# A change to a kernel

A Trainium2 kernel in Tile for eight cores. Each change is traced through the code before it is run; then its result is given, and at the end why.

## The inputs

From the reference program:

~~~python
D_MODEL = 1024
BATCH = 1
SEQ = 512
DEPTH = 2
CHUNK = 64
POOL_WIDTH = D_MODEL // 2
POOL_WINDOWS = (2, 4, 8, 16)
N_POOL_GROUPS = len(POOL_WINDOWS)
POOL_GROUP = POOL_WIDTH // N_POOL_GROUPS
SB_WIDTH = D_MODEL - POOL_WIDTH
SB_HEAD_DIM = 64
SB_HEADS = SB_WIDTH // SB_HEAD_DIM
Q_BLOCK = 128
IN_WIDTH = POOL_WIDTH + 3 * SB_WIDTH
D_FF = 2816
N_EXPERTS = 8
TOP_K = 2
EXPERT_FF = 2816
MOE_BLOCK = 256
N_DENSE = (DEPTH + 1) // 2
N_MOE = DEPTH // 2
DN_ALPHA = (2 * DEPTH) ** 0.25
DN_BETA = (8 * DEPTH) ** -0.25
LN_EPS = 1e-5
kernel_name = "hymba_pool_stickbreak_deepnorm_moe"
_drawn_inputs = setup_float32
def setup_float32(seed: int = 0) -> dict:
    key = jax.random.key(0)
    ks = jax.random.split(key, 24)
    f32 = jnp.float32
    nrm = lambda k, shape, s: jax.random.normal(k, shape, f32) * s
    x = jax.random.normal(ks[0], (BATCH, SEQ, D_MODEL), f32)
    ln_in_g = 1.0 + nrm(ks[1], (D_MODEL,), 0.02)
    ln_in_b = nrm(ks[2], (D_MODEL,), 0.02)
    w_in = nrm(ks[3], (DEPTH, D_MODEL, IN_WIDTH), D_MODEL ** -0.5)
    w_in = w_in.at[:, :, POOL_WIDTH + 2 * SB_WIDTH:].multiply(DN_BETA)
    pool_w = nrm(ks[4], (DEPTH, N_POOL_GROUPS, POOL_GROUP, POOL_GROUP), POOL_GROUP ** -0.5)
    pool_scale = 1.0 + nrm(ks[5], (DEPTH, POOL_WIDTH), 0.1)
    w_out = nrm(ks[6], (DEPTH, D_MODEL, D_MODEL), D_MODEL ** -0.5) * DN_BETA
    ln1_g = 1.0 + nrm(ks[7], (DEPTH, D_MODEL), 0.02)
    ln1_b = nrm(ks[8], (DEPTH, D_MODEL), 0.02)
    ffn_wg = nrm(ks[9], (N_DENSE, D_MODEL, D_FF), D_MODEL ** -0.5)
    ffn_wu = nrm(ks[10], (N_DENSE, D_MODEL, D_FF), D_MODEL ** -0.5)
    ffn_wd = nrm(ks[11], (N_DENSE, D_FF, D_MODEL), D_FF ** -0.5) * DN_BETA
    moe_router = nrm(ks[12], (N_MOE, D_MODEL, N_EXPERTS), D_MODEL ** -0.5)
    moe_wg = nrm(ks[13], (N_MOE, N_EXPERTS, D_MODEL, EXPERT_FF), D_MODEL ** -0.5)
    moe_wu = nrm(ks[14], (N_MOE, N_EXPERTS, D_MODEL, EXPERT_FF), D_MODEL ** -0.5)
    moe_wd = nrm(ks[15], (N_MOE, N_EXPERTS, EXPERT_FF, D_MODEL), EXPERT_FF ** -0.5) * DN_BETA
    ln2_g = 1.0 + nrm(ks[16], (DEPTH, D_MODEL), 0.02)
    ln2_b = nrm(ks[17], (DEPTH, D_MODEL), 0.02)
    return {"x": x, "ln_in_g": ln_in_g, "ln_in_b": ln_in_b, "w_in": w_in, "pool_w": pool_w,
            "pool_scale": pool_scale, "w_out": w_out, "ln1_g": ln1_g, "ln1_b": ln1_b,
            "ffn_wg": ffn_wg, "ffn_wu": ffn_wu, "ffn_wd": ffn_wd, "moe_router": moe_router,
            "moe_wg": moe_wg, "moe_wu": moe_wu, "moe_wd": moe_wd, "ln2_g": ln2_g, "ln2_b": ln2_b}
def setup_float32(seed=0):
    import zlib
    import numpy as np
    out = dict(_drawn_inputs(seed))
    spreads = {}
    factors = {}
    for name, (base, spread) in spreads.items():
        noise = np.random.default_rng([zlib.crc32(name.encode()), seed]).standard_normal(out[name].shape)
        drawn = base * np.exp(spread * noise) if base else spread * noise
        out[name] = __import__('jax').numpy.asarray(drawn.astype(out[name].dtype))
    for name, factor in factors.items():
        out[name] = (out[name] * factor).astype(out[name].dtype)
    return out
def setup_inputs():
    return {k: jnp.asarray(v).astype(jnp.bfloat16) for k, v in setup_float32(0).items()}
~~~

## The kernel

This version passes the check below. Parts that the changes do not touch are left out, as marked.

~~~python
import math
import contextlib
import numpy as np
import ml_dtypes
from concourse import mybir
import concourse.bass as bass
BF = mybir.dt.bfloat16
F32 = mybir.dt.float32
ACT = mybir.ActivationFunctionType
OP = mybir.AluOpType
AX = mybir.AxisListType
G = [list(range(8))]
SHARD = ("core_a", "core_b", "hbm")
ALPHA = math.sqrt(2.0)
EPS = 1e-5
C = 160
CAP = 160
NEG = -1.0e30
# ... lines 19 to 31 left out
def shared_consts():
    i = np.arange(128)
    ident = np.eye(128)
    negm = np.where(i[:, None] >= i[None, :], NEG, 0.0)
    negu = np.where(i[:, None] >= i[None, :], -1.0, 0.0)
    negones = -np.ones((128, 128))
    ones = np.ones((128, 128))
    ustrict = np.where(i[:, None] < i[None, :], 1.0, 0.0)
    slots = np.arange(C) + 1
    iota = np.broadcast_to(slots, (128, C))
    rep = np.concatenate([np.arange(128)] + [np.arange(128, C)] * 4) + 1
    iota2 = np.broadcast_to(rep, (128, rep.size))
# ... lines 44 to 50 stand in the diff
    for c in range(8):
        w = 2 ** (c // 2 + 1)
        d = i[None, :] - i[:, None]
        band = ((d >= 0) & (d < w)).astype(np.float64)
        cnt = np.minimum(i + 1, w)[None, :]
        b0 = band / cnt - np.eye(128)
# ... lines 57 to 69 stand in the diff
    V, S, P, T, SY = nc.vector, nc.scalar, nc.gpsimd, nc.tensor, nc.sync
    with contextlib.ExitStack() as es:
        cst = es.enter_context(tc.sbuf_pool(name="cst", bufs=1))
        sml = es.enter_context(tc.sbuf_pool(name="sml", bufs=1))
        exA = es.enter_context(tc.sbuf_pool(name="exA", bufs=3))
        wkes = contextlib.ExitStack()
        wk = wkes.enter_context(tc.sbuf_pool(name="wk", bufs=2))
        aes = contextlib.ExitStack()
        ap_ = aes.enter_context(tc.sbuf_pool(name="early", bufs=1, side="right"))
        exB = aes.enter_context(tc.sbuf_pool(name="exB", bufs=4, side="right"))
        ps = es.enter_context(tc.psum_pool(name="ps", bufs=7))
        pid = nc.partition_id()
        def bank(shape=(128, 512), dt=F32):
            return ps.tile(list(shape), dt, name="bank", tag="bank")
        def e8(shape, nm):
            return exA.tile(list(shape), BF, name=nm, tag="e8")
        def g8(shape, nm):
            return exB.tile(list(shape), BF, name=nm, tag="g8")
        def after(inst, on, sync=True):
# ... lines 89 to 92 left out
        sc_d = nc.inline_tensor(sc_np, name="shc")
        cc_d = nc.inline_tensor(cc_np, name="crc")
        NSC, NCC = sc_np.shape[1], cc_np.shape[2]
        xs = wk.tile([64, 1024], BF, name="xs", tag="b2", bufs=1)
        SY.dma_start(out=xs[:], in_=ins["x"][0])
# ... lines 98 to 100 left out
        S.dma_start(out=vrows[0:8, :], in_=rows(ins["ln_in_g"][:]))
        S.dma_start(out=vrows[8:16, :], in_=rows(ins["ln_in_b"][:]))
        shc = cst.tile([128, NSC], BF, name="shc")
        SY.dma_start(out=shc[:, 0:768], in_=sc_d[:, 0:768])
        ident = shc[:, 0:128]
        negm = shc[:, 128:256]
        negu = shc[:, 256:384]
        negones = shc[:, 384:512]
        ones = shc[:, 512:640]
        ustrict = shc[:, 640:768]
        iota = shc[:, 768:768 + C]
# ... lines 112 to 117 stand in the diff
            wqk.append(ap_.tile([128, 8, 128], BF, name=f"wqk{l}"))
            wuv.append(ap_.tile([128, 8, 128], BF, name=f"wuv{l}"))
        def load_win(l, on=None):
            a, b = wqk[l], wuv[l]
            for dst, c in ((a[:, :, 0:64], 512), (a[:, :, 64:128], 1024), (b[:, :, 0:64], 0), (b[:, :, 64:128], 1536)):
                i = SY.dma_start(out=dst, in_=w_in_v[l, :, :, bass.ds(pid * 64 + c, 64)])
                if on is not None:
                    after(i, on)
        load_win(0)
        crc = cst.tile([128, NCC], BF, name="crc")
        SY.dma_start(out=crc[:], in_=cc_d[bass.ds(pid, 1), :, :].rearrange("o p f -> p (o f)"))
# ... lines 129 to 136 stand in the diff
        wg0 = ap_.tile([128, 8, 352], BF, name="wg0")
        wu0 = ap_.tile([128, 8, 352], BF, name="wu0")
        wd0 = ap_.tile([128, 3, 8, 128], BF, name="wd0")
        rt = ap_.tile([128, 8, 8], BF, name="rt")
        wd_v = ins["ffn_wd"][0].rearrange("(r f) c -> f r c", r=8)
        MT = [(0, 128), (128, 128), (256, 96)]
        def load(on, dst, src):
            after(SY.dma_start(out=dst, in_=src), on)
        def load_wout(on, l):
            po = ap_.tile([128, 4, 128], BF, name=f"po{l}")
# ... lines 147 to 161 left out
        def load_late(on):
            load_win(1, on)
            for m, (o, n) in enumerate(MT):
# ... lines 165 to 169 left out
        for half in range(2):
            for k in range(8):
                chunks.append((wg, "moe_wg", k, half))
                if k < 5:
                    chunks.append((wu, "moe_wu", k, half))
        def load_expert(n, on):
            for _ in range(n):
                if not chunks:
                    return
                w, nm, k, half = chunks.pop(0)
                sl = slice(half * 1408, (half + 1) * 1408)
                i = SY.dma_start(out=w[k][:, sl], in_=ins[nm][0, 0, k * 128:(k + 1) * 128, sl])
# ... lines 182 to 185 left out
        S.preload_act_table_set("softplus")
        nh = cst.tile([128, 4], F32, name="nh")
        P.memset(nh[:], -0.5)
# ... lines 189 to 192 left out
        def warm(n, w=512):
            for _ in range(n):
                T.matmul(wbank[:, 0:w], lhsT=wz[:, 0:128], rhs=wz[:, 0:w], start=True, stop=True)
        VI = {"in_g": 0, "in_b": 1, "l1g0": 2, "l1g1": 3, "l1b0": 4, "l1b1": 5, "l2g0": 6, "l2b0": 7}
# ... lines 197 to 201 left out
        def vectors():
            b = bank((128, 72), BF)
            T.transpose(b[:], vrows[:], ident[0:72, 0:72])
            V.tensor_copy(vT[:], b[:])
            V.tensor_copy(vTf[:], vT[:])
            V.tensor_copy(vown[:], vTf[:, 0:64].rearrange("p (v k) -> p v k", k=8)[:, :, bass.ds(pid, 1)].rearrange("p v o -> p (v o)"))
            V.tensor_scalar(vowna[:], vown[:], ALPHA, None, OP.mult)
        def vcol(nm, k, f=False):
            c = VI[nm] * 8 + k
            return (vTf if f else vT)[:, c:c + 1]
        def send(cc, i, dst, src):
            inc = cc.remote_dma_broadcast_einops(dst, src, remote_sem=cc.sems[i], repeat="R p f -> S p R f")
            cc.wait_inc(cc.sems[i], inc, acquire=[dst])
            return cc.last_trigger
        def fold_pool_a(l):
            po, pp = stage[l]
            b = bank((128, 4, 128), BF)
            for g in range(4):
                T.transpose(b[:, g, :], pp[:, g, :], ident)
            ppT = wk.tile([128, 4, 128], BF, name="ppT", tag="ppT", bufs=1)
            for g in range(4):
                S.activation(ppT[:, g, :], b[:, g, :], ACT.Copy, scale=vTf[:, 64 + l * 4 + g:65 + l * 4 + g])
            return ppT
        def fold_pool_b(l, ppT):
            po, pp = stage[l]
            for q in range(2):
                b = bank((64, 4, 128))
# ... lines 229 to 231 left out
                (S.copy if l else V.tensor_copy)(weff[l][0:64, 4 * q:4 * q + 4, 0:128], b[:])
        def gb_cols(nm, gn, bn):
            t = cst.tile([128, 8, 2], BF, name=nm)
# ... lines 235 to 237 left out
        def corr_cols(ws, gbc, n):
            tiles = [(i, min(o, n - 128)) for i in range(len(ws)) for o in range(0, n, 128)]
            b = bank((128, len(tiles), 2))
            for q, (i, o) in enumerate(tiles):
                for k in range(8):
                    T.matmul(b[:, q, :], lhsT=ws[i][:, k, o:o + 128], rhs=gbc[:, k, :], start=(q == 0 and k == 0), stop=(k == 7), skip_group_check=True)
# ... lines 244 to 246 left out
        def corr_rows(nm, nw, n, col, tiles):
            c = cst.tile([2, nw, n], BF, name=f"cr{nm}")
            for i in range(nw):
                b = bank((2, n))
                for q, (j, o) in enumerate(tiles):
                    if j == i:
                        T.matmul(b[:, o:o + 128], lhsT=col[:, q, :], rhs=ident, start=True, stop=True)
                S.copy(c[:, i, :], b[:])
            corr[nm] = c
        def stats_of(r, cc, i, dst):
            sq = wk.tile([128, 256], BF, name="sq")
            V.tensor_tensor(sq[:], r, r, OP.mult)
            b = bank((128, 2, 2))
            for u in range(2):
                for j, s_ in enumerate((r, sq[:])):
                    T.matmul(b[:, u, j:j + 1], lhsT=s_[:, u * 128:(u + 1) * 128], rhs=ones[:, 0:1], start=True, stop=True)
            so = wk.tile([128, 4], F32, name="so")
            V.tensor_scalar(so[:], b[:].rearrange("p u j -> p (u j)"), 1.0 / 1024, None, OP.mult)
            return send(cc, i, dst, so[:])
        class Stats:
            def cols(self, sta, nm):
                s4 = wk.tile([128, 2, 2], F32, name="s4")
                V.tensor_reduce(s4[:].rearrange("p u j -> p (u j)"), sta.rearrange("p s f -> p f s"), AX.X, OP.add)
                c = wk.tile([128, 2], F32, name="c5")
                mu, var = s4[:, :, 0], c[:]
                V.tensor_tensor(var, mu, mu, OP.mult)
                V.scalar_tensor_tensor(var, s4[:, :, 1], EPS, var, OP.add, OP.subtract)
                V.tensor_scalar(var, var, EPS, None, OP.max)
                rsk = sml.tile([128, 2], F32, name=f"rsk{nm}")
                P.tensor_tensor(rsk[:], var, nh[:, 0:2], OP.pow)
                rw = wk.tile([128, 2, 5], BF, name="rw")
                V.tensor_copy(rw[:, :, 0], mu)
                V.tensor_tensor(rw[:, :, 1], var, rsk[:], OP.mult)
                V.tensor_copy(rw[:, :, 2], rsk[:])
                V.tensor_tensor(rw[:, :, 3], rsk[:], rw[:, :, 2], OP.subtract)
                V.tensor_tensor(rw[:, :, 4], mu, rsk[:], OP.mult)
                self.rs, self.rw, self.nm = rsk, rw, nm
                return self
            def rows_(self):
                b = bank((5, 256))
                for u in range(2):
                    T.matmul(b[:, u * 128:(u + 1) * 128], lhsT=self.rw[:, u, :], rhs=ident, start=True, stop=True)
                self.rows = sml.tile([5, 256], BF, name=f"rows{self.nm}")
                V.tensor_copy(self.rows[:], b[:])
            def rep_(self):
                b = bank((128, 2, 256))
                T.matmul(b[:, 0, :], lhsT=selrs, rhs=self.rows[:], start=True, stop=True)
                T.matmul(b[:, 1, :], lhsT=selmm, rhs=self.rows[:], start=True, stop=True)
                self.rep = wk.tile([128, 2, 256], F32, name="rep", bufs=2)
                S.copy(self.rep[:], b[:])
        def own_normed(r, st, gi, bi):
            t1 = wk.tile([128, 256], F32, name="t1", bufs=1)
            h = wk.tile([128, 256], BF, name="hown", bufs=2)
            V.tensor_tensor(t1[:], r, st.rep[:, 0, :], OP.mult)
            V.tensor_tensor(t1[:], t1[:], st.rep[:, 1, :], OP.subtract)
            V.tensor_scalar(h[:], t1[:], vowna[:, VI[gi]:VI[gi] + 1], vowna[:, VI[bi]:VI[bi] + 1], OP.mult, OP.add)
            return h
        class Mixer:
# ... lines 305 to 327 left out
            def qk_out(self, h):
                hs, b = slice(h * 256, (h + 1) * 256), self.bq[h]
                if self.l == 1:
                    st = self.st[h]
# ... lines 332 to 348 left out
            def uv_out(self, h):
                b = self.bu[h]
                if self.l == 1:
                    st = self.st[h]
# ... lines 353 to 383 left out
                at = wk.tile([128, 512], BF, name="at", bufs=2)
# ... lines 385 to 394 left out
            def pool(self):
# ... lines 396 to 402 left out
                inc = self.cc.remote_dma_broadcast_einops(dst, src, remote_sem=self.cc.sems[0], repeat="R p h f -> S p h R f")
                self.cc.wait_inc(self.cc.sems[0], inc, acquire=[dst])
# ... lines 405 to 409 left out
        with tc.collective(replica_groups=G, shared_outs=[xT[:], ya[:], ra[:], sta[0][:], sta[1][:]], sems=9) as cc:
            warm(WARM[0])
            stt = wk.tile([64, 2, 6], F32, name="stt", bufs=1)
            mv = wk.tile([64, 2], F32, name="mv", bufs=1)
            ve = wk.tile([64, 1], F32, name="ve", bufs=1)
            rs = wk.tile([64, 1], F32, name="rs", bufs=1)
# ... lines 416 to 424 left out
            V.tensor_scalar(xs[:], xs[:], mv[:, 0:1], rs[:], OP.subtract, OP.mult)
            xo = wk.tile([128, 8, 64], BF, name="xo", tag="ppT", bufs=1)
            for q in range(2):
                b = bank((128, 4, 64), BF)
                for i in range(4):
                    k = 4 * q + i
                    T.transpose(b[:, i, :], xs[:, k * 128:(k + 1) * 128], ident[0:64, 0:64])
                for i in range(4):
                    k = 4 * q + i
                    if i % 2 == 0:
                        S.activation(xo[:, k, :], b[:, i, :], ACT.Identity, bias=vT0[:, 8 + k:9 + k], scale=vT0[:, k:k + 1])
                    else:
                        V.tensor_scalar(xo[:, k, :], b[:, i, :], vT0[:, k:k + 1], vT0[:, 8 + k:9 + k], OP.mult, OP.add)
                trx = send(cc, 7 + q, xT[:, :, 4 * q:4 * q + 4, :].rearrange("p r k t -> p r (k t)"), xo[:, 4 * q:4 * q + 4, :].rearrange("p k t -> p (k t)"))
            load_early(trx)
            warm(WARM[1])
            mx = Mixer(0, xT, None, cc, ya)
# ... lines 442 to 462 left out
            S.preload_act_table_set("silu_and_others")
            ppT = fold_pool_a(0)
            def own_x(h):
                return xT[:, 4 * h:4 * h + 4, bass.ds(pid, 1), :].rearrange("p r o t -> p (r o) t")
            pre = []
            for h in range(2):
                q = wk.tile([128, 256], BF, name="pre")
                V.tensor_scalar(q[:].rearrange("p (r t) -> p r t", r=4), own_x(h), vowna[:, 2:3], None, OP.mult)
                pre.append(q)
# ... lines 472 to 476 left out
            for h in range(2):
                b = bank((128, 256))
                for r in range(8):
                    T.matmul(b[:], lhsT=weff[0][:, r, 0:128], rhs=ya[:, h, r, :], start=(r == 0), stop=(r == 7))
                wob.append(b)
            for h in range(2):
                b = wob[h]
                rg_ = wk.tile([128, 256], BF, name="rsc")
                V.scalar_tensor_tensor(rg_[:], b[:], vown[:, 2:3], pre[h][:], OP.mult, OP.add)
                send(cc, 3 + 2 * h, ra[:, h], rg_[:])
                V.scalar_tensor_tensor(r0[h][:].rearrange("p (r t) -> p r t", r=4), own_x(h), ALPHA, b[:].rearrange("p (r t) -> p r t", r=4), OP.mult, OP.add)
                trst = stats_of(r0[h][:], cc, 4 + 2 * h, sta[h][:])
# ... lines 489 to 494 left out
        with tc.collective(replica_groups=G, shared_outs=[gt[0][:], gt[1][:], gt[2][:], rb_[:], stb[0][:], stb[1][:]], sems=10) as cc:
            lst = [Stats(), Stats()]
            bs = {}
            def ffn_mm(h, m, i):
                o, n = MT[m]
                if i == 0:
                    bs[h, m] = bank((128, 2, 256))
                b = bs[h, m]
                for k in range(8):
                    T.matmul(b[0:n, i, :], lhsT=(wg0, wu0)[i][:, k, o:o + n], rhs=ra[:, h, k, :], start=(k == 0 and i == 0), stop=False, skip_group_check=True)
            tgs = {}
            def ffn_corr(h, m):
                o, n = MT[m]
                b = bs[h, m]
                for i in range(2):
                    T.matmul(b[0:n, i, :], lhsT=corr["gu"][:, i, o:o + n], rhs=lst[h].rows[0:2, :], start=False, stop=True, skip_group_check=True)
                tg = tgs[h, m] = wk.tile([128, 2, 256], BF, name="tg")
                V.tensor_tensor(tg[0:n], b[0:n], lst[h].rep[0:n, 0:1, :].broadcast_to([n, 2, 256]), OP.mult)
                sg = wk.tile([128, 256], BF, name="sg")
                S.activation(sg[0:n, :], tg[0:n, 0, :], ACT.Silu)
                return sg
            def ffn_out(h, m, sg):
                o, n = MT[m]
                G_ = wk.tile([128, 256], BF, name="G")
                V.tensor_tensor(G_[0:n, :], sg[0:n, :], tgs[h, m][0:n, 1, :], OP.mult)
                return send(cc, 3 * h + m, gt[m][0:n, h], G_[0:n, :])
# ... lines 521 to 550 left out
            S.preload_act_table_set("softplus")
            hg, hown, wdb = [], [], []
            for h in range(2):
                hown.append(own_normed(r0[h][:], lst[h], "l1g0", "l1b0"))
                q = wk.tile([128, 256], BF, name="pre")
                V.tensor_scalar(q[:], hown[h][:], vown[:, 6:7], None, OP.mult)
                hg.append(q)
            wdb = {}
            def down(h, m):
                o, n = MT[m]
                if m == 0:
                    wdb[h] = bank((128, 256))
                for r in range(8):
                    T.matmul(wdb[h][:], lhsT=wd0[0:n, m, r, :], rhs=gt[m][0:n, h, r, :], start=(m == 0 and r == 0), stop=(m == 2 and r == 7))
            def down_out(h):
                rg_ = wk.tile([128, 256], BF, name="rsc")
                V.scalar_tensor_tensor(rg_[:], wdb[h][:], vown[:, 6:7], hg[h][:], OP.mult, OP.add)
                send(cc, 6 + 2 * h, rb_[:, h], rg_[:])
                V.tensor_tensor(r1[h][:], wdb[h][:], hown[h][:], OP.add)
# ... lines 570 to 574 left out
            stats_of(r1[0][:], cc, 7, stb[0][:])
            down(1, 2)
            down_out(1)
            trst = stats_of(r1[1][:], cc, 9, stb[1][:])
            c2 = corr_cols((wqk[1], wuv[1]), gb2, 128)
            ppT = fold_pool_a(1)
            corr_rows("qkuv", 2, 128, *c2)
            fold_pool_b(1, ppT)
        rg = ap_.tile([128, 8, 8], BF, name="rg")
        rbt = ap_.tile([128, 8, 8], BF, name="rbt")
        gbR = cst.tile([128, 2, 8], F32, name="gbR")
        idR = cst.tile([128, 137], BF, name="idR")
        wTs = {}
        def router_a():
# ... lines 589 to 595 stand in the diff
                b = bank((128, 8))
# ... lines 597 to 602 stand in the diff
                b = bank((128, 4, 128), BF)
                for r in range(4):
                    T.transpose(b[:, r, :], weff[1][:, 4 * q + r, 0:128], ident)
                S.copy(wT[:, 4 * q:4 * q + 4, :], b[:])
            return wT
        def ext_b(wT):
            b = bank((128, 8, 16))
            for r in range(8):
                T.matmul(b[:, r, 0:9], lhsT=wT[:, r, :], rhs=idR[:, 128:137], start=True, stop=True)
            S.copy(weff[1][:, :, 128:137], b[:, :, 0:9])
        ya = e8((128, 2, 8, 256), "ya")
        rM = e8((128, 2, 8, 256), "rM")
        stM = [sml.tile([128, 8, 20], F32, name=f"stM{h}", bufs=1) for h in range(2)]
        lst = [Stats(), Stats()]
        with tc.collective(replica_groups=G, shared_outs=[ya[:], rM[:], stM[0][:], stM[1][:]], sems=7) as cc:
            mx = Mixer(1, rb_, lst, cc, ya)
            lst[0].cols(stb[0][:], "b0")
# ... lines 620 to 626 left out
            lst[1].cols(stb[1][:], "b1")
            mx.scores(0, 0)
            lst[1].rows_()
            mx.uv_out(0)
            router_a()
            wT = ext_a()
            lst[1].rep_()
            load_expert(10, f1)
            mx.qk_out(1)
            mx.uv_out(1)
# ... lines 637 to 645 stand in the diff
            mx.expo(0, 0)
            mx.y_out(0)
            mx.expo(1, 0)
            mx.expo(1, 1)
            mx.y_out(1)
            S.preload_act_table_set("silu_and_others")
            hown.append(own_normed(r1[1][:], lst[1], "l2g0", "l2b0"))
            wob = []
            for h in range(2):
                b = bank((128, 2, 137))
                for u in range(2):
                    T.matmul(b[:, u, :], lhsT=hown[h][:, u * 128:(u + 1) * 128], rhs=idR[:], start=(u == 0), stop=False, skip_group_check=True)
                wob.append(b)
            for h in range(2):
                b = wob[h]
                for u in range(2):
                    for r in range(8):
                        T.matmul(b[:, u, :], lhsT=ya[:, h, r, u * 128:(u + 1) * 128], rhs=weff[1][:, r, :], start=False, stop=(r == 7), skip_group_check=True)
# ... lines 664 to 667 left out
                for u in range(2):
                    S.activation(junk[:], b[:, u, 0:128], ACT.Square, accum_out=sto[:, u, 9:10])
                V.tensor_copy(sto[:, :, 0:9], b[:, :, 128:137])
                send(cc, 3 + 2 * h, rM[:, h], rtm[:].rearrange("p t f -> p (t f)"))
                trm = send(cc, 4 + 2 * h, stM[h][:], sto[:].rearrange("p t f -> p (t f)"))
# ... lines 673 to 677 left out
        gb = late.tile([64, 4, 1024], BF, name="gb")
        for i, nm in enumerate(("ln1_g", "ln1_b", "ln2_g", "ln2_b")):
            after(SY.dma_start(out=gb[:, i, :], in_=ins[nm][1:2, :].broadcast_to([64, 1024])), trm)
        load_expert(32, trm)
        wd = [late.tile([128, 2, 1024], BF, name=f"wd_{k}") for k in range(11)]
        for k in range(11):
            i = SY.dma_start(out=wd[k][:], in_=ins["moe_wd"][0, 0, k * 256:(k + 1) * 256, :].rearrange("(j p) d -> p j d", p=128))
            after(i, trm)
        st = sml.tile([128, 4, 10], F32, name="st", bufs=1)
        for h in range(2):
# ... lines 688 to 726 stand in the diff
        gate = mo.tile([128, 4], F32, name="gate", bufs=1)
        S.activation(gate[:], d2[:], ACT.Tanh, scale=0.5)
        pos = mo.tile([128, 4], F32, name="pos", bufs=1)
        V.scalar_tensor_tensor(pos[:], b[:], 1.0, mb[:], OP.add, OP.mult)
# ... lines 731 to 764 stand in the diff
                for k in range(8):
                    T.matmul(b[:, i, :], lhsT=wt[k][:, j * 128:(j + 1) * 128], rhs=hs[:, k, :], start=(k == 0), stop=(k == 7))
# ... lines 767 to 785 stand in the diff
            P2 = mo.tile([128, 4, C], BF, name="P2", tag="Pm", bufs=1)
            G2 = mo.tile([128, 4, 256], BF, name="G2", tag="Pg", bufs=1)
            for t in range(4):
                V.tensor_scalar(P2[:, t, 0:128], iota[:, 0:128], p2[:, t:t + 1], None, OP.is_equal)
                V.tensor_scalar(G2[:, t, 0:128], iota[:, 0:128], p2[:, t:t + 1], gate[:, t:t + 1], OP.is_equal, OP.mult)
            T2 = mo.tile([128, 8, C], BF, name="T2", tag="hs", bufs=1)
            b = bank((128, 4, 128), BF)
            for t in range(4):
                T.transpose(b[:, t, :], G2[:, t, 0:128], ident)
            V.tensor_copy(T2[:, 0:4, 0:128].rearrange("q t (s p) -> q s t p", p=16), b[:].rearrange("q a b -> q (a b)").rearrange("q (s t p) -> q s t p", s=8, t=4))
            A = e8((128, 32, 128), "ovA")
            for k in range(8):
                b = bank((128, 128))
                for t in range(4):
                    T.matmul(b[:], lhsT=xh[:, t, k * 128:(k + 1) * 128], rhs=P2[:, t, 0:128], start=(t == 0), stop=(t == 3))
                V.tensor_scalar(A[:, 22 + k, :], b[:], vcol("l1g1", k, True), vcol("l1b1", k, True), OP.mult, OP.add)
            for j in range(22):
                b = bank((128, 2, 128))
                for i, wt in enumerate((wg, wu)):
                    for k in range(8):
                        T.matmul(b[:, i, :], lhsT=wt[k][:, j * 128:(j + 1) * 128], rhs=A[:, 22 + k, :], start=(k == 0), stop=(k == 7))
                sg = mo.tile([128, C], BF, name="sge", bufs=3)
                S.activation(sg[:, 0:128], b[:, 0, :], ACT.Silu)
                V.tensor_tensor(A[:, j, :], b[:, 1, :], sg[:, 0:128], OP.mult)
            for h in range(2):
                sl = slice(h * 512, (h + 1) * 512)
                b = bank()
                for j in range(22):
                    T.matmul(b[:], lhsT=A[:, j, :], rhs=wd[j // 2][:, j % 2, sl], start=(j == 0), stop=(j == 21))
                y2 = mo.tile([128, 2, 512], BF, name="y2", tag="ysb", bufs=2)
                S.copy(y2[:, 0, :], b[:])
                s2 = mo.tile([128, 4, 512], BF, name="s2", tag="sc", bufs=1)
                for t in range(4):
                    b = bank()
                    T.matmul(b[:], lhsT=T2[:, t, 0:128], rhs=y2[:, 0, :], start=True, stop=True)
                    V.tensor_copy(s2[:, t, :], b[:])
                r2 = e8((64, 8, 512), "ovr")
                with tc.collective(replica_groups=G, shared_outs=[r2[:]], sems=1) as cc:
                    inc = cc.remote_dma_broadcast_einops(r2[:], s2[:], remote_sem=cc.sems[0], rearrange="R (S p) t d -> S (t p) R d", sizes={"p": 16})
                    cc.wait_inc(cc.sems[0], inc, acquire=[r2[:]])
                b = bank((64, 512))
                for r in range(8):
# ... lines 828 to 898 stand in the diff
            for blk in range(-(-(512 - CAP) // 128)):
                overflow(blk)
            rest()
~~~

## The check

Each version is built for the chip and then run in the instruction-level simulator with its race detector on. The run must end, and the outputs must be finite and agree with the reference within bounds. A version can fail by a data race, a semaphore race, a deadlock, NaN or inf, wrong values, a read of memory that it has not written, or a refusal by the build. The simulator fills memory that was never written with NaN and refuses most reads of bytes that still belong to an earlier tile. Tile gives a tile its slot at its first write; tiles of one tag take their slots in the order in which the code first writes them, while other ready work may be reordered; a deadlock over slots is found when the kernel is built.

## Change 1, to the kernel above

~~~diff
--- before.py
+++ after.py
@@ -44,7 +44,11 @@
     rep = np.zeros((128, 256))
     rep[2:4, 0:128] = 1.0
     rep[4, 128:256] = 1.0
-    return np.concatenate([ident, negm, negu, negones, ones, ustrict, iota, iota2, rep], axis=1).astype(bf16)
+    rsel = np.zeros((128, 4, 64))
+    for q in range(128):
+        for t in range(4):
+            rsel[q, t, t * 16 + q % 16] = 1.0
+    return np.concatenate([ident, negm, negu, negones, ones, ustrict, iota, iota2, rep, rsel.reshape(128, 256)], axis=1).astype(bf16)
 def core_consts():
     i = np.arange(128)
     out = []
@@ -57,13 +61,9 @@
         b1 = band / w - np.eye(128)
         d2 = d + 128
         boff = ((d2 >= 0) & (d2 < w)).astype(np.float64) / w
-        sel = np.zeros((128, 4, 64))
-        for q in range(64):
-            tok = 64 * c + q
-            sel[tok % 128, tok // 128, q] = 1.0
-        oneh = np.zeros((128, 8))
-        oneh[:, c] = 1.0
-        out.append(np.concatenate([b0, b1, boff, sel.reshape(128, 256), oneh], axis=1))
+        sel = np.zeros((128, 64))
+        sel[(64 * c + np.arange(64)) % 128, np.arange(64)] = 1.0
+        out.append(np.concatenate([b0, b1, boff, sel], axis=1))
     return np.stack(out).astype(bf16)
 def kernel(tc, ins, outs):
     nc = tc.nc
@@ -112,6 +112,7 @@
         iota2 = shc[:, 768 + C:768 + C + 256]
         selrs = shc[0:5, 1024 + C:1152 + C]
         selmm = shc[0:5, 1152 + C:1280 + C]
+        rsel = shc[:, 1280 + C:1536 + C].rearrange("p (t m) -> p t m", t=4)
         w_in_v = ins["w_in"].rearrange("l (k p) c -> l p k c", p=128)
         wqk, wuv = [], []
         for l in range(2):
@@ -129,8 +130,7 @@
         band0 = crc[:, 0:128]
         band1 = crc[:, 128:256]
         bandx = crc[:, 256:384]
-        sel = crc[:, 384:640].rearrange("p (t q) -> p t q", t=4)
-        oneh = crc[:, 640:648]
+        sel = crc[:, 384:448]
         SY.dma_start(out=shc[:, 768:NSC], in_=sc_d[:, 768:NSC])
         weff = [ap_.tile([128, 8, 137], BF, name=f"weff{l}") for l in range(2)]
         stage = {}
@@ -589,7 +589,6 @@
             V.tensor_tensor(rg[:], rt[:], vT[:, 24:32].unsqueeze(2).broadcast_to([128, 8, 8]), OP.mult)
             V.tensor_tensor(rbt[:], rt[:], vT[:, 40:48].unsqueeze(2).broadcast_to([128, 8, 8]), OP.mult)
             V.tensor_copy(idR[:, 0:128], ident)
-            V.tensor_copy(idR[:, 128:136], rg[:, bass.ds(pid, 1), :].rearrange("p o e -> p (o e)"))
             V.memset(idR[:, 136:137], 1.0)
         def router_b():
             for i, src in enumerate((rg, rbt)):
@@ -597,6 +596,7 @@
                 for k in range(8):
                     T.matmul(b[:], lhsT=ones, rhs=src[:, k, :], start=(k == 0), stop=(k == 7))
                 V.tensor_copy(gbR[:, i, :], b[:])
+            V.scalar_tensor_tensor(idR[:, 128:136], gbR[:, 0, :], -1.0 / 1024, rg[:, bass.ds(pid, 1), :].rearrange("p o e -> p (o e)"), OP.mult, OP.add)
         def ext_a():
             wT = wk.tile([128, 8, 128], BF, name="wT", tag="b2", bufs=1)
             for q in range(2):
@@ -637,9 +637,9 @@
             mx.suffix(0, 0)
             mx.scores(1, 0)
             mx.scores(1, 1)
+            router_b()
             ext_b(wT)
             mx.pool()
-            router_b()
             hown = [own_normed(r1[0][:], lst[0], "l2g0", "l2b0")]
             mx.suffix(1, 0)
             mx.suffix(1, 1)
@@ -688,39 +688,33 @@
             V.tensor_reduce(st[:, 2 * h:2 * h + 2, :].rearrange("p t f -> p (t f)"), stM[h][:].rearrange("p s f -> p f s"), AX.X, OP.add)
         wkes.close()
         mo = es.enter_context(tc.sbuf_pool(name="mo", bufs=1, reuse_waits="tile"))
-        mu = mo.tile([128, 4], F32, name="mu4", bufs=1)
-        V.tensor_scalar(mu[:], st[:, :, 8], 1.0 / 1024, None, OP.mult)
         va = mo.tile([128, 4], F32, name="va4", bufs=1)
-        V.tensor_tensor(va[:], mu[:], mu[:], OP.mult)
-        V.scalar_tensor_tensor(va[:], st[:, :, 9], 1.0 / 1024, va[:], OP.mult, OP.subtract)
+        V.scalar_tensor_tensor(va[:], st[:, :, 8], -1.0 / 1024 ** 2, st[:, :, 8], OP.mult, OP.mult)
+        V.scalar_tensor_tensor(va[:], st[:, :, 9], 1.0 / 1024, va[:], OP.mult, OP.add)
         V.tensor_scalar(va[:], va[:], 0.0, EPS, OP.max, OP.add)
         rs = mo.tile([128, 4], F32, name="rs4", bufs=1)
         P.tensor_tensor(rs[:], va[:], nh[:], OP.pow)
-        nmr = mo.tile([128, 4], F32, name="nmr", bufs=1)
-        V.scalar_tensor_tensor(nmr[:], mu[:], -1.0, rs[:], OP.mult, OP.mult)
-        xh = e8((128, 4, 1024), "xh")
-        for t in range(4):
-            S.activation(xh[:, t, :].rearrange("p (s c) -> p s c", s=8), rM[:, t // 2, :, (t % 2) * 128:(t % 2 + 1) * 128], ACT.Identity, bias=nmr[:, t:t + 1], scale=rs[:, t:t + 1])
+        mu = mo.tile([128, 4], F32, name="mu4", bufs=1)
+        V.tensor_scalar(mu[:], st[:, :, 8], 1.0 / 1024, None, OP.mult)
+        nmu = mo.tile([128, 4], BF, name="nmu", bufs=1)
+        V.tensor_scalar(nmu[:], st[:, :, 8], -1.0 / 1024, None, OP.mult)
         lg = mo.tile([128, 4, 8], F32, name="lg", bufs=1)
-        tm = mo.tile([128, 4, 8], F32, name="tm", bufs=1)
         def bt(ap):
             return ap.unsqueeze(2).broadcast_to([128, 4, 8])
-        def be(ap):
-            return ap.unsqueeze(1).broadcast_to([128, 4, 8])
-        V.tensor_tensor(tm[:], bt(mu[:]), be(gbR[:, 0, :]), OP.mult)
-        V.tensor_tensor(lg[:], st[:, :, 0:8], tm[:], OP.subtract)
-        V.tensor_tensor(lg[:], lg[:], bt(rs[:]), OP.mult)
-        V.tensor_tensor(lg[:], lg[:], be(gbR[:, 1, :]), OP.add)
+        for t in range(4):
+            V.scalar_tensor_tensor(lg[:, t, :], st[:, t, 0:8], rs[:, t:t + 1], gbR[:, 1, :], OP.mult, OP.add)
         m8 = mo.tile([128, 4, 8], F32, name="m8", bufs=1)
         for t in range(4):
             V.max(m8[:, t, :], lg[:, t, :])
         lo = lg[:, :, bass.ds(pid, 1)].rearrange("p t o -> p (t o)")
         mb = mo.tile([128, 4], BF, name="mb2", bufs=1)
         V.tensor_tensor(mb[:], lo, m8[:, :, 1], OP.is_ge)
+        warm(18)
         b = bank((128, 4))
         T.matmul(b[:], lhsT=ustrict, rhs=mb[:], start=True, stop=False, skip_group_check=True)
         for t in range(3):
             T.matmul(b[:, t + 1:4], lhsT=ones, rhs=mb[:, t:t + 1].broadcast_to([128, 3 - t]), start=False, stop=(t == 2), skip_group_check=True)
+        warm(4)
         d2 = mo.tile([128, 4], F32, name="d2", bufs=1)
         V.tensor_tensor(d2[:], m8[:, :, 1], m8[:, :, 0], OP.add)
         V.scalar_tensor_tensor(d2[:], lo, 2.0, d2[:], OP.mult, OP.subtract)
@@ -731,34 +725,65 @@
         Pm = mo.tile([128, 4, C], BF, name="Pm", tag="Pm", bufs=1)
         Pg = mo.tile([128, 4, 256], BF, name="Pg", tag="Pg", bufs=1)
         for t in range(4):
-            V.tensor_scalar(Pm[:, t, :], iota, pos[:, t:t + 1], None, OP.is_equal)
+            V.tensor_scalar(Pm[:, t, :], iota, pos[:, t:t + 1], rs[:, t:t + 1], OP.is_equal, OP.mult)
+        mrow = mo.tile([1, C], BF, name="mrow", bufs=1)
+        hs = mo.tile([128, 8, C], BF, name="hs", tag="hs", bufs=1)
+        def raw(k, t):
+            return rM[:, t // 2, k, (t % 2) * 128:(t % 2 + 1) * 128]
+        hb = [bank((128, 3, C)) for _ in range(3)]
+        for t in range(4):
+            for k in range(3):
+                T.matmul(hb[0][:, k, :], lhsT=raw(k, t), rhs=Pm[:, t, :], start=(k == 0 and t == 0), stop=False, skip_group_check=True)
+        b = bank((1, C))
+        for t in range(4):
+            T.matmul(b[:], lhsT=nmu[:, t:t + 1], rhs=Pm[:, t, :], start=(t == 0), stop=(t == 3))
+        V.tensor_copy(mrow[:], b[:])
+        for k in range(8):
+            o = hb[k // 3][:, k % 3, :]
+            if k >= 3:
+                for t in range(4):
+                    T.matmul(o, lhsT=raw(k, t), rhs=Pm[:, t, :], start=(k % 3 == 0 and t == 0), stop=False, skip_group_check=True)
+            if k in (5, 7):
+                for q in ((0, 1, 2, 3, 4, 5) if k == 5 else (6, 7)):
+                    T.matmul(hb[q // 3][:, q % 3, :], lhsT=ones[0:1, :], rhs=mrow[:], start=False, stop=True, skip_group_check=True)
+                    if q // 3 == 1:
+                        S.activation(hs[:, q, :], hb[q // 3][:, q % 3, :], ACT.Identity, bias=vcol("l1b1", q, True), scale=vcol("l1g1", q, True))
+                    else:
+                        V.tensor_scalar(hs[:, q, :], hb[q // 3][:, q % 3, :], vcol("l1g1", q, True), vcol("l1b1", q, True), OP.mult, OP.add)
+        GE = mo.tile([128, 22, C], BF, name="GE", tag="GE", bufs=1)
+        xh = e8((128, 4, 1024), "xh")
+        hx = mo.tile([128, 2, 512], BF, name="hx", tag="ysb", bufs=2)
         hr = mo.tile([64, 1024], BF, name="hr", bufs=1)
-        hrb = []
-        for h in range(2):
-            b = bank((64, 512))
+        nmr = mo.tile([128, 4], F32, name="nmr", bufs=1)
+        PT = mo.tile([128, 2, 4, 128], BF, name="PT", bufs=1)
+        need = mo.tile([1, 1], mybir.dt.int32, name="need", bufs=1)
+        def slots_needed():
+            mk = mo.tile([128, 4, 8], BF, name="mk", bufs=1)
+            V.tensor_tensor(mk[:], lg[:], bt(m8[:, :, 1]), OP.is_ge)
+            b = bank((1, 8))
             for t in range(4):
-                T.matmul(b[:], lhsT=sel[:, t, :], rhs=xh[:, t, h * 512:(h + 1) * 512], start=(t == 0), stop=(t == 3))
-            hrb.append(b)
-        hs = mo.tile([128, 8, C], BF, name="hs", tag="hs", bufs=1)
-        for k in range(8):
-            b = bank((128, C))
+                T.matmul(b[:], lhsT=ones[:, 0:1], rhs=mk[:, t, :], start=(t == 0), stop=(t == 3))
+            V.tensor_reduce(need[:], b[:], AX.X, OP.max)
+        def gate_matrix():
+            V.tensor_scalar(gate[:], gate[:], 0.5, 0.5, OP.mult, OP.add)
+            V.scalar_tensor_tensor(nmr[:], mu[:], -1.0, rs[:], OP.mult, OP.mult)
             for t in range(4):
-                T.matmul(b[:], lhsT=xh[:, t, k * 128:(k + 1) * 128], rhs=Pm[:, t, :], start=(t == 0), stop=(t == 3))
-            if k % 2 == 0:
-                S.activation(hs[:, k, :], b[:], ACT.Identity, bias=vcol("l1b1", k, True), scale=vcol("l1g1", k, True))
-            else:
-                V.tensor_scalar(hs[:, k, :], b[:], vcol("l1g1", k, True), vcol("l1b1", k, True), OP.mult, OP.add)
-        mk = mo.tile([128, 4, 8], BF, name="mk", bufs=1)
-        V.tensor_tensor(mk[:], lg[:], bt(m8[:, :, 1]), OP.is_ge)
-        b = bank((1, 8))
-        for t in range(4):
-            T.matmul(b[:], lhsT=ones[:, 0:1], rhs=mk[:, t, :], start=(t == 0), stop=(t == 3))
-        need = mo.tile([1, 1], mybir.dt.int32, name="need", bufs=1)
-        V.tensor_reduce(need[:], b[:], AX.X, OP.max)
-        V.tensor_scalar(gate[:], gate[:], 0.5, 0.5, OP.mult, OP.add)
-        for t in range(4):
-            V.tensor_scalar(Pg[:, t, :], iota2, pos[:, t:t + 1], gate[:, t:t + 1], OP.is_equal, OP.mult)
-        GE = mo.tile([128, 22, C], BF, name="GE", bufs=1)
+                V.tensor_scalar(Pg[:, t, :], iota2, pos[:, t:t + 1], gate[:, t:t + 1], OP.is_equal, OP.mult)
+        def normed(t, o):
+            S.activation(xh[:, t, o * 512:(o + 1) * 512].rearrange("p (s c) -> p s c", s=4), rM[:, t // 2, 4 * o:4 * o + 4, (t % 2) * 128:(t % 2 + 1) * 128], ACT.Identity, bias=nmr[:, t:t + 1], scale=rs[:, t:t + 1])
+        def residual():
+            V.tensor_copy(hx[:].rearrange("p c d -> p (c d)"), xh[:, bass.ds(pid // 2, 1), :].rearrange("p o d -> p (o d)"))
+            for o in range(0, 1024, 512):
+                b = bank((64, 512))
+                T.matmul(b[:], lhsT=sel, rhs=hx[:, o // 512, :], start=True, stop=True)
+                V.tensor_tensor(hr[:, o:o + 512], b[:], gb[:, 0, o:o + 512], OP.mult)
+            V.tensor_tensor(hr[:], hr[:], gb[:, 1, :], OP.add)
+            V.tensor_scalar(hr[:], hr[:], ALPHA, None, OP.mult)
+        def gate_matrix_t(k):
+            b = bank((128, 512), BF)
+            for t in range(4):
+                T.transpose(b[:, t * 128:(t + 1) * 128], Pg[:, t, k * 128:(k + 1) * 128], ident)
+            V.tensor_copy(PT[:, k].rearrange("q t (s p) -> q s t p", p=16), b[:].rearrange("q (s t p) -> q s t p", s=8, t=4))
         for j in range(22):
             b = bank((128, 2, C))
             for i, wt in enumerate((wg, wu)):
@@ -767,19 +792,18 @@
             sg = mo.tile([128, C], BF, name="sge", bufs=3)
             S.activation(sg[:], b[:, 0, :], ACT.Silu)
             V.tensor_tensor(GE[:, j, :], b[:, 1, :], sg[:], OP.mult)
-            if j == 8:
+            if j == 0:
+                gate_matrix()
+            if j == 1:
+                slots_needed()
+            if 2 <= j < 10:
+                normed((j - 2) // 2, j % 2)
+            if j == 11:
                 many = nc.values_load(need[0:1, 0:1], min_val=0, max_val=512)
-        for h in range(2):
-            tmp = mo.tile([64, 512], BF, name="tmpr")
-            V.tensor_tensor(tmp[:], hrb[h][:], gb[:, 0, h * 512:(h + 1) * 512], OP.mult)
-            V.tensor_tensor(tmp[:], tmp[:], gb[:, 1, h * 512:(h + 1) * 512], OP.add)
-            V.tensor_scalar(hr[:, h * 512:(h + 1) * 512], tmp[:], ALPHA, None, OP.mult)
-        PT = mo.tile([128, 2, 4, 128], BF, name="PT", bufs=1)
-        for k in range(2):
-            b = bank((128, 512), BF)
-            for t in range(4):
-                T.transpose(b[:, t * 128:(t + 1) * 128], Pg[:, t, k * 128:(k + 1) * 128], ident)
-            V.tensor_copy(PT[:, k].rearrange("q t (s p) -> q s t p", p=16), b[:].rearrange("q (s t p) -> q s t p", s=8, t=4))
+            if j in (12, 13):
+                gate_matrix_t(j - 12)
+            if j == 15:
+                residual()
         def overflow(blk):
             p2 = mo.tile([128, 4], F32, name="p2", tag="pos2", bufs=1)
             V.tensor_scalar(p2[:], pos[:], float(-(CAP + 128 * blk)), None, OP.add)
@@ -828,71 +852,105 @@
                     T.matmul(b[:], lhsT=ident[0:64, 0:64], rhs=r2[:, r, :], start=(r == 0), stop=(r == 7))
                 V.tensor_tensor(hr[:, sl], hr[:, sl], b[:], OP.add)
         def rest():
-            stt = mo.tile([64, 2, 6], F32, name="sttf", bufs=1)
-            ys, rcs, fin_b = {}, {}, []
-            def down0(h):
-                b = ys[h, 0] = bank()
-                for j in range(22):
-                    T.matmul(b[:], lhsT=GE[:, j, 0:128], rhs=wd[j // 2][:, j % 2, h * 512:(h + 1) * 512], start=(j == 0), stop=(j == 21))
+            pieces = [(0, 512), (512, 256), (768, 256)]
+            stt = mo.tile([64, 3, 6], F32, name="sttf", bufs=1)
+            rc = e8((128, 4, 1024), "rc")
+            rcs = [rc[:].rearrange("p t d -> p (t d)")[:, 4 * o:4 * (o + n)].rearrange("p (t d) -> p t d", t=4) for o, n in pieces]
+            fa = [e8((64, 8, 512), f"fa{h}") for h in range(2)]
+            fas = [fa[0][:]] + [fa[1][:].rearrange("p r d -> p (r d)")[:, 2048 * q:2048 * (q + 1)].rearrange("p (r d) -> p r d", r=8) for q in range(2)]
+            fin = mo.tile([64, 1024], BF, name="fin", bufs=1)
+            ysb = [mo.tile([128, 2, 512], BF, name="ysb", tag="ysb", bufs=2) for _ in range(2)]
+            y0, fb, fg, scs = {}, {}, {}, {}
+            fgt = mo.tile([128, 8, C], BF, name="fgt", tag="hs", bufs=1)
+            def down0(q, lo=0, hi=22):
+                o, n = pieces[q]
+                if lo == 0:
+                    y0[q] = bank((128, n))
+                for j in range(lo, hi):
+                    T.matmul(y0[q][:], lhsT=GE[:, j, 0:128], rhs=wd[j // 2][:, j % 2, o:o + n], start=(j == 0), stop=(j == 21))
             def down1(h):
-                b = ys[h, 1] = bank()
+                b = bank()
                 for j in range(22):
                     q = j % 4
                     T.matmul(b[32 * q:32 * q + 32, :], lhsT=GE[:, j, 128:C], rhs=wd[j // 2][:, j % 2, h * 512:(h + 1) * 512], start=(j < 4), stop=(j >= 18), skip_group_check=True)
-            def y_copy(h):
-                ysb = ys[h] = mo.tile([128, 2, 512], BF, name="ysb", tag="ysb", bufs=2)
-                V.tensor_copy(ysb[:, 0, :], ys[h, 0][:])
-                S.copy(ysb[:, 1, :], ys[h, 1][:])
-            def scatter(cc, h):
-                sc = mo.tile([128, 4, 512], BF, name="sc", tag="sc", bufs=1)
+                S.copy(ysb[h][:, 1, :], b[:])
+            def y_copy(q):
+                o, n = pieces[q]
+                V.tensor_copy(ysb[o // 512][:, 0, o % 512:o % 512 + n], y0[q][:])
+            def scatter(cc, q):
+                o, n = pieces[q]
+                h, p = o // 512, o % 512
+                if q < 2:
+                    scs[0] = mo.tile([128, 4, 512], BF, name="sc", tag="sc", bufs=1)
+                sc = scs[0] if q == 0 else scs[0][:].rearrange("p (a t) d -> p a (t d)", a=2)[:, q - 1].rearrange("p (t d) -> p t d", t=4)
+                per = 512 // n
+                for g in range(4 // per):
+                    b = bank((128, per, n))
+                    for k in (1, 0):
+                        for i in range(per):
+                            T.matmul(b[:, i, :], lhsT=PT[:, k, g * per + i, :], rhs=ysb[h][:, k, p:p + n], start=(k == 1 and i == 0), stop=(k == 0), skip_group_check=True)
+                    if g % 2 == 0:
+                        S.copy(sc[:, g * per:(g + 1) * per, :], b[:])
+                    else:
+                        V.tensor_copy(sc[:, g * per:(g + 1) * per, :], b[:])
+                inc = cc.remote_dma_broadcast_einops(rcs[q], sc[:] if q == 0 else sc, remote_sem=cc.sems[q], rearrange="R (S p) t d -> S (R p) t d", sizes={"p": 16})
+                cc.wait_inc(cc.sems[q], inc, acquire=[rcs[q]])
+            def total(q):
+                o, n = pieces[q]
+                f = fb[q] = bank((64, n))
+                T.matmul(f[:], lhsT=ident[0:64, 0:64], rhs=hr[:, o:o + n], start=True, stop=False)
                 for t in range(4):
-                    b = bank()
-                    for k in range(2):
-                        T.matmul(b[:], lhsT=PT[:, k, t, :], rhs=ys[h][:, k, :], start=(k == 0), stop=(k == 1))
-                    if t % 2 == 0:
-                        S.copy(sc[:, t, :], b[:])
+                    T.matmul(f[:], lhsT=rsel[:, t, :], rhs=rcs[q][:, t, :], start=False, stop=(t == 3))
+                V.bn_stats(stt[:, q, :], f[:])
+                if q < 2:
+                    times_g(q)
+            def times_g(q):
+                o, n = pieces[q]
+                fg[q] = fgt[0:64].rearrange("p k c -> p (k c)")[:, o:o + n]
+                V.tensor_tensor(fg[q], fb[q][:], gb[:, 2, o:o + n], OP.mult)
+            with tc.collective(replica_groups=G, shared_outs=[rc[:], fa[0][:], fa[1][:]], sems=6) as cc:
+                down0(0)
+                y_copy(0)
+                down1(0)
+                down1(1)
+                scatter(cc, 0)
+                down0(1)
+                y_copy(1)
+                down0(2, 0, 11)
+                scatter(cc, 1)
+                down0(2, 11, 22)
+                y_copy(2)
+                scatter(cc, 2)
+                total(0)
+                total(1)
+                warm(6)
+                total(2)
+                mv = mo.tile([64, 2], F32, name="mvf", bufs=1)
+                V.bn_aggr(mv[:], stt[:].rearrange("p a b -> p (a b)"))
+                ve = mo.tile([64, 1], F32, name="vef", bufs=1)
+                V.tensor_scalar(ve[:], mv[:, 1:2], EPS, None, OP.add)
+                rsf = mo.tile([64, 1], F32, name="rsf", bufs=1)
+                P.tensor_tensor(rsf[:], ve[:], nh[0:64, 0:1], OP.pow)
+                times_g(2)
+                nm = mo.tile([64, 1], F32, name="nmf", bufs=1)
+                V.scalar_tensor_tensor(nm[:], mv[:, 0:1], -1.0, rsf[:], OP.mult, OP.mult)
+                vb = mo.tile([128, 4, 256], BF, name="vb", tag="Pg", bufs=1)
+                vb = vb[0:64].rearrange("p t d -> p (t d)")
+                for q, (o, n) in enumerate(pieces):
+                    sl = slice(o, o + n)
+                    if q == 0:
+                        V.tensor_scalar(vb[:, sl], gb[:, 2, sl], nm[:], None, OP.mult)
                     else:
-                        V.tensor_copy(sc[:, t, :], b[:])
-                inc = cc.remote_dma_broadcast_einops(rcs[h][:], sc[:], remote_sem=cc.sems[h], rearrange="R (S p) t d -> S (t p) R d", sizes={"p": 16})
-                cc.wait_inc(cc.sems[h], inc, acquire=[rcs[h][:]])
-            def gather_sum(h):
-                f = bank((64, 512))
-                T.matmul(f[:], lhsT=ident[0:64, 0:64], rhs=hr[:, h * 512:(h + 1) * 512], start=True, stop=False)
-                for r in range(8):
-                    T.matmul(f[:], lhsT=ident[0:64, 0:64], rhs=rcs[h][:, r, :], start=False, stop=(r == 7))
-                V.bn_stats(stt[:, h, :], f[:])
-                fin_b.append(f)
-            for h in range(2):
-                rcs[h] = e8((64, 8, 512), f"rc{h}")
-            with tc.collective(replica_groups=G, shared_outs=[rcs[0][:], rcs[1][:]], sems=2) as cc:
-                down0(0)
-                down1(0)
-                y_copy(0)
-                down0(1)
-                scatter(cc, 0)
-                down1(1)
-                y_copy(1)
-                gather_sum(0)
-                scatter(cc, 1)
-                gather_sum(1)
-            mv = mo.tile([64, 2], F32, name="mvf", bufs=1)
-            V.bn_aggr(mv[:], stt[:].rearrange("p a b -> p (a b)"))
-            ve = mo.tile([64, 1], F32, name="vef", bufs=1)
-            V.tensor_scalar(ve[:], mv[:, 1:2], EPS, None, OP.add)
-            rsf = mo.tile([64, 1], F32, name="rsf", bufs=1)
-            P.tensor_tensor(rsf[:], ve[:], nh[0:64, 0:1], OP.pow)
-            fin = mo.tile([64, 1024], BF, name="fin", bufs=1)
-            for h in range(2):
-                sl = slice(h * 512, (h + 1) * 512)
-                V.tensor_scalar(fin[:, sl], fin_b[h][:], mv[:, 0:1], rsf[:], OP.subtract, OP.mult)
-                V.tensor_tensor(fin[:, sl], fin[:, sl], gb[:, 2, sl], OP.mult)
-                V.tensor_tensor(fin[:, sl], fin[:, sl], gb[:, 3, sl], OP.add)
-            for h in range(2):
-                sl = slice(h * 512, (h + 1) * 512)
-                fa = e8((64, 8, 512), "fa")
-                with tc.collective(replica_groups=G, shared_outs=[fa[:]], sems=1) as cc:
-                    send(cc, 0, fa[:], fin[:, sl])
-                SY.dma_start(out=outs[0][0][:, sl].rearrange("(r p) d -> p r d", p=64), in_=fa[:])
+                        S.activation(vb[:, sl], gb[:, 2, sl], ACT.Copy, scale=nm[:])
+                    if q == 0:
+                        S.activation(fg[q], fg[q], ACT.Copy, scale=rsf[:])
+                    else:
+                        V.tensor_scalar(fg[q], fg[q], rsf[:], None, OP.mult)
+                    V.tensor_tensor(vb[:, sl], vb[:, sl], gb[:, 3, sl], OP.add)
+                    V.tensor_tensor(fin[:, sl], fg[q], vb[:, sl], OP.add)
+                    send(cc, 3 + q, fas[q], fin[:, sl])
+            for q, (o, n) in enumerate(pieces):
+                SY.dma_start(out=outs[0][0][:, o:o + n].rearrange("(r p) d -> p r d", p=64), in_=fas[q])
         with tc.If(many <= CAP, preferred_fallthrough_block=True) as few:
             rest()
         with few.Else():
~~~

### Trace

1. Hunks in order.
- Shared constants gain `rsel` (128×256 columns), so the width goes from 1280+C to 1536+C.
- Core constants: `sel` shrinks to (128, 64) and `oneh` goes.
- The `rsel` and `sel` views are redefined.
- `idR[:, 128:136]` moves from router_a to router_b with a centring term, and router_b now precedes ext_b.
- Router statistics are rewritten; `Pm` is scaled by `rs`; the gather reads `rM` directly into `hb`, three banks.
- `xh`, `Pg`, `hr` and `need` are produced inside the 22-trip GE loop; `hx` shares tag "ysb".
- `rest()` becomes three pieces with one collective of 6 semaphores. Its e8 tiles are `rc`, `fa0` and `fa1`; `fgt` takes tag "hs" and `vb` takes tag "Pg".

2. Constants. iota starts at 768 and is C wide; iota2 and rep take 256 each, which ends at 1280+C. `rsel = shc[:, 1280 + C:1536 + C]` fits, and `shc[:, 768:NSC]` loads it. In crc, 3×128+64 = 448, so `crc[:, 384:448]` is the last column range. Other uses of `oneh` in left-out lines cannot be seen.

3. Is `idR` written before its readers? `router_b()` writes columns 128:136, then `ext_b(wT)` reads `idR[:, 128:137]`; wob reads all of it later. Column 136 and columns 0:128 come from router_a. The new columns are rg minus its column sum over 1024, so `st[:, :, 0:8]` already holds the sum of r·rg minus mu times the sum of rg. Dropping the `tm` subtraction therefore agrees. Rounding the centred column to bf16 is of the same size as other bf16 errors here.

4. Variance: st8·(-1/1024²)·st8 = -mu², then st9/1024 is added, then max and EPS. Same value as before. `lg` is st·rs + gbR[:,1], per t, with a [128,1] fp32 scalar. Legal.

5. Gather. A bank of `hb` holds 3·160 fp32 = 1920 bytes, under 2 KiB. In hb[0], (k=0, t=0) starts; k=1 and k=2 begin without start on cleared bits, and so overwrite, as the Trainium skill's PSUM page states. At k=3 and k=6 the same happens in hb[1] and hb[2]. The mean row, `ones[0:1, :]` times `mrow`, adds -mu·rs to every partition. All q of hb[0] and hb[1] are finished at k=5, and q=6,7 at k=7; each is read after its stop. The affine step follows. Values agree with normalise-then-select, apart from bf16 rounding.

6. GE loop. j=0 writes `gate`, `nmr` and `Pg`; j=2..9 calls normed(0..3, 0..1), which covers xh fully; j=11 loads `need`, written at j=1; j=12 and j=13 make PT; j=15 calls residual. There `pid // 2` picks the 128-token tile holding tokens 64c..64c+63, and sel picks rows (64c+i)%128. Both agree with the old four-tile select.

7. Scatter, q=0: per=1, four banks of 512. q=1: per=2, g=0,1; k=1,i=0 starts, k=1,i=1 overwrites on clear bits, and k=0 adds. q=2 likewise, into the second half of the q=1 `sc` tile, which is disjoint from the half being sent. PT puts token 64s+16t+p at partition 16s+p, block t. The receiver gets partition 16R+p; `rsel[q, t, t*16 + q % 16]` sums over R into row 16t+p. Right for q=0, p=0, t=0 and for q=127, t=3 (row 63).

8. Views. rc columns are 0:2048, 2048:3072 and 3072:4096; fa[1] splits into two halves of 2048, each (8, 256). Semaphores are 0..2 for the scatters and 3..5 for the sends, one transfer each. No wait is shared.

9. Tags "ysb", "hs", "Pg", "sc". Is an old tile read after a new one needs its slot? hx is last read at j=15, before ysb[1] is written in down1(1). hs is last read at j=21, before fgt. Pg is last read at j=13, before vb. The q=1 sc waits for the q=0 send. None of hx, hs or Pg is read in the Else branch, so these rotate.

10. Tag "e8" has `bufs=3` in exA. Which of its tiles are alive inside the first branch? `xh` is one: it is read in residual before the If, but also in overflow, `lhsT=xh[:, t, k * 128:(k + 1) * 128]`, and overflow is called under `few.Else()`. A tile's release depends on all its accessors, so xh's release comes after the Else reads, which stand later in the code than the first `rest()`.

11. Count in the first `rest()`. `shared_outs=[rc[:], fa[0][:], fa[1][:]]` needs all three tiles in one collective: rc receives the scatters and is read by total(0..2), while fa0 and fa1 are acquired by the sends and read by the output DMAs after the block. Slots: xh holds one, rc one, fa0 one. That is three of three; fa1 needs a fourth.

12. Can one of them go early? rc's last read is total(2), but fa1 is listed at the collective's entry, before rc is even filled, so it cannot wait for rc. fa0 is read by `SY.dma_start` after the block. xh waits for the Else branch, which is scheduled after the first branch. So fa1 waits for xh, xh waits for Else, and Else waits for the branch that contains fa1.

13. Did the old code need that slot? Old `rest()` held rcs[0] and rcs[1] beside xh, exactly three, and each `fa` came after gather_sum had freed an rcs tile. In Else, overflow has xh, ovA and ovr, again three. The first branch of the new code reaches four.

14. Would release be judged per branch? On the path taken nothing reads xh after fa1 is written, so a scheduler that frees per branch could build it. The printed lines do not show such a rule, and the Trainium skill does not say.

15. Remaining places. PSUM: y0[2] is held across scatter(1) with one or two working banks; fb takes three; all under seven. `warm` uses wbank and wz, whose pool lines are left out. The final arithmetic fg·rsf + (g·(-mu·rsf) + b) equals the old form; pieces of 512, 256 and 256 give unequal bn_stats counts, which the count fields carry.

16. Weighing. The arithmetic, indices and semaphores close. The one finding is the e8 tag: four live tiles on three slots in the first branch, with xh pinned by the Else branch. It would be met at the build, before any run, as a slot wait that cannot end. The forecast is a deadlock, with some doubt about how releases across the two branches are handled.

Verdict before the run: it deadlocks (chance of passing: 35 in 100).

### Result

The version deadlocked.

~~~text
concourse.bass_interp.DeadlockException: Deadlock detected!
Tile fa1_1956 (needed by I-1961, InstRemoteDMABroadcastHostgenTriggerAnt from kernel.py::911) is waiting for a slot of tag 'e8' of pool 'exA' (bufs=3); all of that tag's slots are held by fa0_1955, rc_1954, xh_1449.
Tile sc_2090 (needed by I-2096, InstTensorCopy from kernel.py::893) is waiting for a slot of tag 'sc' (without tag= or offset=, a tile's tag is its name) of pool 'mo' (bufs=1); all of that tag's slots are held by sc_2035.
If the tiles on a line above must be live at the same time, raise bufs= for their tag or give some of them another tag.
Core 0, ins I-1962, InstRegisterAlu from kernel.py::911 deadlocked waiting for instruction I-1961, InstRemoteDMABroadcastHostgenTriggerAnt from kernel.py::911 to start in instruction I-1962
Core 0, ins I-2052, InstRemoteDMABroadcastHostgenTriggerAnt from kernel.py::896 deadlocked waiting for instruction I-1961, InstRemoteDMABroadcastHostgenTriggerAnt from kernel.py::911 to complete in instruction I-2052
Core 0, ins I-2052, InstRemoteDMABroadcastHostgenTriggerAnt from kernel.py::896 deadlocked waiting for instruction I-1962, InstRegisterAlu from kernel.py::911 to start in instruction I-2052
Core 0, ins I-2053, InstRemoteWaitInc from kernel.py::897 deadlocked waiting for instruction I-2052, InstRemoteDMABroadcastHostgenTriggerAnt from kernel.py::896 to complete in instruction I-2053
Core 0, ins I-2053, InstRemoteWaitInc from kernel.py::897 deadlocked waiting for instruction I-1961, InstRemoteDMABroadcastHostgenTriggerAnt from kernel.py::911 to complete in instruction I-2053
Core 0, ins I-2103, InstRemoteDMABroadcastHostgenTriggerAnt from kernel.py::896 deadlocked waiting for instruction I-2102, InstTensorCopy from kernel.py::895 to complete in instruction I-2103
Core 0, ins I-2103, InstRemoteDMABroadcastHostgenTriggerAnt from kernel.py::896 deadlocked waiting for instruction I-2096, InstTensorCopy from kernel.py::893 to complete in instruction I-2103
[cut]
~~~

## Trying a fix

Steps 10 to 12 found it. `fa1_1956` waits for a slot of 'e8' in `exA` (bufs=3), held by `fa0_1955`, `rc_1954` and `xh_1449`; its user I-1961, line 911, is the collective's entry. The waits on `sc_2035` follow from it. A later second collective lets `fa1` inherit `rc`'s slot.

~~~diff
--- before.py
+++ after.py
@@ -909,5 +909,5 @@
                 fg[q] = fgt[0:64].rearrange("p k c -> p (k c)")[:, o:o + n]
                 V.tensor_tensor(fg[q], fb[q][:], gb[:, 2, o:o + n], OP.mult)
-            with tc.collective(replica_groups=G, shared_outs=[rc[:], fa[0][:], fa[1][:]], sems=6) as cc:
+            with tc.collective(replica_groups=G, shared_outs=[rc[:]], sems=3) as cc:
                 down0(0)
                 y_copy(0)
@@ -926,4 +926,5 @@
                 warm(6)
                 total(2)
+            with tc.collective(replica_groups=G, shared_outs=[fa[0][:], fa[1][:]], sems=3) as cc:
                 mv = mo.tile([64, 2], F32, name="mvf", bufs=1)
                 V.bn_aggr(mv[:], stt[:].rearrange("p a b -> p (a b)"))
@@ -949,5 +950,5 @@
                     V.tensor_tensor(vb[:, sl], vb[:, sl], gb[:, 3, sl], OP.add)
                     V.tensor_tensor(fin[:, sl], fg[q], vb[:, sl], OP.add)
-                    send(cc, 3 + q, fas[q], fin[:, sl])
+                    send(cc, q, fas[q], fin[:, sl])
             for q, (o, n) in enumerate(pieces):
                 SY.dma_start(out=outs[0][0][:, o:o + n].rearrange("(r p) d -> p r d", p=64), in_=fas[q])
~~~

The first collective now needs one slot beside `xh`. The second is entered after `total(2)`, the last read of `rc`, so `fa0` takes the third slot and `fa1` follows `rc`: never more than three. No space is added. The sends use semaphores 0 to 2 of their own collective. The risks are an additional entry handshake inside both arms, which the old code also had, and a fault in the new arithmetic or tag rotations that the deadlock hid. Chance of passing: 77 in 100.

The patched version passed the check.

The run confirms the slot count and that the `sc` waits followed from it; the patched version was not run on a chip. The patch cures the fault for the check. It gives up the single collective: readiness for `fa0` and `fa1` can no longer be announced before `rc` is filled, because `fa1` waits for the last read of `rc`. The pass does not show each rewritten hunk right on its own.

## Why change 1 failed

The rule comes from the message and the code: tiles listed in one collective's `shared_outs` need their slots together at its entry, and a tile stays held at least until its last accessor, one in a later-written branch included. Before the change `rest()` held `rcs[0]` and `rcs[1]` beside `xh`, and each `fa` came in its own later collective, after the gather sums had read the `rcs` tiles.

On a chip. The build stops while the instructions are being ordered, so no program exists and nothing reaches a chip.

The trace in hindsight. The forecast was right, and steps 10 to 12 decided it. Step 13's account of the old order also holds, and the patched version returns to that order for the `fa` tiles alone.

Step 14 left open whether releases go per branch; the message settles that `xh` still held its slot in the first branch. Step 9's note that the second `sc` waits for the first send holds too: that wait could not end while the send was stuck behind the collective's entry.

Steps 2 and 15 name left-out lines, for other uses of `oneh` and for `wbank` and `wz`; nothing in the verdict rested on them.

To carry over. When a change merges collectives and lists several tiles of one tag in `shared_outs`, count those tiles together with every earlier tile of the tag that code after the collective's entry still uses, a later-written branch included, or that was written before the `If` and is used in either branch, and compare the sum with `bufs`.
